# A change to a kernel

A Trainium2 kernel in raw Bass. Each change is traced through the code before it is run; then its result is given, and at the end why.

## The inputs

From the reference program:

~~~python
D_MODEL = 1024
BATCH = 1
SEQ = 256
DEPTH = 2
N_MIXERS = 4
ALPHA = (2 * DEPTH) ** 0.25
BETA = (8 * DEPTH) ** -0.25
LN_EPS = 1e-5
ML_HEADS = 4
ML_DV = D_MODEL // ML_HEADS
ML_DK = ML_DV // 2
ML_CHUNK = 64
ML_IN = 2 * ML_HEADS * ML_DK + 2 * D_MODEL + 4 * ML_HEADS
GLA_HEADS = 4
GLA_DK = D_MODEL // 2 // GLA_HEADS
GLA_DV = D_MODEL // GLA_HEADS
GLA_RANK = 16
GLA_TAU = 16.0
GLA_CHUNK = 32
GLA_IN = 2 * GLA_HEADS * GLA_DK + 2 * D_MODEL + 2 * GLA_RANK
LRU_WIDTH = D_MODEL
LRU_BLOCKS = 4
LRU_BW = LRU_WIDTH // LRU_BLOCKS
CONV_WIDTH = 4
LRU_C = 8.0
LRU_IN = 2 * LRU_WIDTH
MLA_HEADS = 8
MLA_NOPE = 128
MLA_ROPE = 64
MLA_DV = 128
MLA_Q_RANK = 384
MLA_KV_RANK = 256
MLA_IN = MLA_Q_RANK + MLA_KV_RANK + MLA_ROPE
ROPE_THETA = 10000.0
Q_BLOCK = 128
N_EXPERTS = 16
EXPERT_FF = 1024
CAPACITY_FACTOR = 2
N_MLSTM = (DEPTH - 0 + N_MIXERS - 1) // N_MIXERS
N_GLA = (DEPTH - 1 + N_MIXERS - 1) // N_MIXERS
N_LRU = (DEPTH - 2 + N_MIXERS - 1) // N_MIXERS
DEPTH_2 = 1
def setup_inputs(seed=0):
    out = dict(first_inputs(seed))
    for name, value in second_inputs(seed + 1).items():
        if name != "x":
            out[name + "_2"] = value
    return out
def setup_inputs(seed=0):
    import zlib
    import numpy as np
    out = dict(_drawn_inputs(seed))
    spreads = {}
    factors = {'mlstm_norm_g': 8.0,
     'gla_gate_b': 5.401,
     'gla_norm_g': 8.0,
     'attn_norm_2': 7.44,
     'ffn_norm_2': 3.907,
     'conv_b_2': 3.917,
     'final_norm_2': 2.865}
    for name, (base, spread) in spreads.items():
        noise = np.random.default_rng([zlib.crc32(name.encode()), seed]).standard_normal(out[name].shape)
        drawn = base * np.exp(spread * noise) if base else spread * noise
        out[name] = __import__('jax').numpy.asarray(drawn.astype(out[name].dtype))
    for name, factor in factors.items():
        out[name] = (out[name] * factor).astype(out[name].dtype)
    return out
~~~

## The kernel

This version passes the check below. Parts that the changes do not touch are left out, as marked.

~~~python
import math
from contextlib import ExitStack
import numpy as np
import concourse.bass as bass
from concourse import mybir
ALU = mybir.AluOpType
ACT = mybir.ActivationFunctionType
AX = mybir.AxisListType
F32 = mybir.dt.float32
U8 = mybir.dt.uint8
P = 128
S = 256
TT = S // P
D = 1024
KC = D // P
DEPTH = 2
ALPHA = (2 * DEPTH) ** 0.25
LN_EPS = 1e-5
RMS_EPS = 1e-6
BIG = 1e30
H = 4
DK = 128
DV = 256
VW = DV + 1
GLA_TAU = 16.0
RANK = 16
E = 16
CAP = 2 * S // E
EG = P // CAP
NG = E // EG
AH = 16
AD = 64
BUCKETS = 32
MAXDIST = 128
FF = 2816
FB = FF // P
UPT = FF // S
SLOTS = 8
TILE = 4096
TPE = 6
T_MLSTM = 0
T_MOE = [8, 112]
T_GLA = 104
T_QKV = 208
T_WO = 214
T_UP = 216
T_DOWN = T_UP + UPT
N_DOWN = (FB + 3) // 4
LEVELS = [64, 32, 16, 8, 4, 2, 1]
WROW = 3 * P
ROOM = 9600
ROOM_SLOTS = 2
ROOM_FREE = [T_MLSTM + 5, T_GLA + 5]
def ring_plan():
    slots, before = [], []
    last = {s: None for s in range(SLOTS)}
    for n in range(T_DOWN + N_DOWN):
        layer = next((i for i, base in enumerate(T_MOE) if base <= n < base + E * TPE), None)
        def freed(s):
            if s < SLOTS:
                return -1 if last[s] is None else last[s]
            had = last.get((layer, s))
            return ROOM_FREE[layer] + 0.5 if had is None else had
        s = min(range(SLOTS if layer is None else SLOTS + ROOM_SLOTS), key=freed)
        key = s if s < SLOTS else (layer, s)
        slots.append(s)
        before.append(last.get(key))
        last[key] = n
    return slots, before
SLOT_OF, TILE_BEFORE = ring_plan()
def constants():
# ... lines 72 to 74 left out
    after = np.where(i[:, None] > i[None, :], BIG, 0).astype(np.float32)
    before = np.where(i[:, None] < i[None, :], BIG, 0).astype(np.float32)
    slots = np.tile(np.arange(1, CAP + 1, dtype=np.float32), (P, 1))
    n = np.arange(DEPTH * E)
    logit_of = (i[:, None] % (DEPTH * E) == n[None, :]).astype(np.float32)
    main = np.concatenate([ident, flip, after, before, slots, logit_of], 1)
    masks = np.zeros((P, len(LEVELS), P), np.float32)
    for lv, L in enumerate(LEVELS):
        masks[:, lv] = (i[:, None] // L) == (i[None, :] // L ^ 1)
# ... lines 84 to 89 left out
    onehot = (np.arange(BUCKETS)[:, None] == bucket[None, :]).astype(np.float32)
    return main, masks.reshape(P, -1), onehot
def build(nc, t, out):
    with ExitStack() as ctx:
        build_in(nc, t, out, ctx)
def build_in(nc, t, out, ctx):
    def sem(name):
        return ctx.enter_context(nc.semaphore(name))
    def sbuf(name, cols, dt=F32):
        return ctx.enter_context(nc.sbuf_tensor(name, [P, cols], dt))
    ring = sbuf("weight_ring", SLOTS * TILE)
    consts = sbuf("consts", 4 * P + CAP + DEPTH * E)
    ident = consts[:, 0:P]
# ... lines 103 to 109 left out
    router_t = sbuf("router", DEPTH * KC * E)
    level_masks = sbuf("level_masks", 2 * len(LEVELS) * 64, U8)
    x_tok_t = sbuf("x_tok", TT * D)
    xT_t = sbuf("xT", KC * S)
# ... lines 114 to 124 left out
    def rooms(*sizes):
        at, got = 0, []
        for n in sizes:
            got.append(room[:, at:at + n])
            at += n
        assert at <= ROOM, at
        return got
    stats = small[:, 0:48].rearrange("p (n s) -> p n s", s=6)
    meanvar = small[:, 48:64].rearrange("p (n s) -> p n s", s=2)
# ... lines 134 to 164 left out
    gate_b_cols = small[:, 80:88]
    A = gb_t[:, :].rearrange("p (s h t) -> p s h t", s=TT, h=H)
    selg_t, aff_t, affT_t, work_t, picked_t, part_t, _ = rooms(S, 32, 256, 256, 256, S, 96)
    x_perm = acc_t[:, :].rearrange("p (t k n) -> p t k n", t=TT, k=KC)
    xin_t, exp_t = x_tok_t[:, 0:1024], x_tok_t[:, 1024:2048]
    sel_t, turned_t = xT_t[:, 0:1024], xT_t[:, 1024:1024 + 2 * S]
    hid, silu_g = xT_t[:, 1536:1536 + S], xT_t[:, 1792:1792 + S]
    xinT = xin_t.rearrange("p (k n) -> p k n", k=KC)
    sel = sel_t.rearrange("p (t n) -> p t n", t=TT)
    selg = selg_t.rearrange("p (t n) -> p t n", t=TT)
    hid_blocks = hid.rearrange("p (n k) -> p k n", k=KC)
    hidT = turned_t[:, 0:S].rearrange("p (k n) -> p k n", k=KC)
    selT = turned_t[:, S:2 * S]
    w_router = router_t[:, :].rearrange("p (k l n) -> p k l n", l=DEPTH, k=KC)
    aff = aff_t.rearrange("p (t e) -> p t e", t=TT)
    top8 = small[0:E, 160:192]
    row_max_r = small[:, 136:138]
    row_sum_r = small[:, 138:140]
    inv_sum_r = small[:, 140:142]
    aqk_t, av_t, prob_t, probT_t = rooms(16 * S, TT * D, 1536, 768)
    aqk = aqk_t.rearrange("p (n s) -> p n s", s=S)
    av = av_t.rearrange("p (t d) -> p t d", t=TT)
    probs = prob_t.rearrange("p (b n) -> p b n", b=4)
    probsT = probT_t.rearrange("p (b n) -> p b n", b=2)
    bias_flip = acc_t[:, :].rearrange("p (b h n) -> p b h n", b=2, h=4)
    neg_max = small[:, 192:200]
    prob_sum = small[:, 200:208]
    inv_prob = small[:, 208:216]
    rel_T = room[0:BUCKETS, 8900:8916]
    dist_hot = room[0:BUCKETS, 8400:8400 + S]
    bias_rows = room[0:AH, 8960:8960 + WROW]
    ffh_t, conv_t, convw_t, _ = rooms(FB * S, 2 * 1024, 4 * 2 * FB, 984)
    convrow_t = room[:, 8864:8864 + 4 * P]
    ffh = ffh_t.rearrange("p (n s) -> p n s", s=S)
    conv = conv_t.rearrange("p (b n s) -> p b n s", b=2, s=S)
    conv_cols = convw_t.rearrange("p (j n) -> p j n", j=4)
    conv_rows = convrow_t[0:2 * FB, :].rearrange("p (j n) -> p j n", j=4)
    square_sum = small[:, 156:158]
    half_squares = small[:, 244:248]
    PS = [ctx.enter_context(nc.psum_tensor(f"bank{i}", [P, 512], F32)) for i in range(8)]
    bias_dram = nc.dram_tensor("bias_rows_dram", (AH, WROW), F32, kind="Internal")
    landed = [sem(f"landed{i}") for i in range(SLOTS + ROOM_SLOTS)]
    tile_used = sem("tile_used")
    ident_landed = sem("ident_landed")
    const_landed = sem("const_landed")
    x_landed = [sem(f"x_landed{i}") for i in range(TT)]
    first_half_landed = sem("first_half_landed")
    small_landed = [sem(f"small_landed{i}") for i in range(6)]
    rows_landed = sem("rows_landed")
    gain_landed = sem("gain_landed")
    router_landed = sem("router_landed")
    ones_ready = sem("ones_ready")
    masks_ready = sem("masks_ready")
    tokens_ready = sem("tokens_ready")
    tr_done = sem("tr_done")
    tr_act, tr_dve = sem("tr_act"), sem("tr_dve")
    proj_act, proj_dve = sem("proj_act"), sem("proj_dve")
    piece_done = sem("piece_done")
    piece_out = sem("piece_out")
    gate_ready = sem("gate_ready")
    out_rows = sem("out_rows")
    var_ready = sem("var_ready")
    root_done = sem("root_done")
    x_sum = sem("x_sum")
    dve_seq, act_seq = sem("dve_seq"), sem("act_seq")
    zeros_ready = sem("zeros_ready")
    gates_zero = sem("gates_zero")
    gates_done = sem("gates_done")
    gates_biased = sem("gates_biased")
    gates_split = sem("gates_split")
    gate_soft = sem("gate_soft")
    gate_rows = sem("gate_rows")
    gate_columns = sem("gate_columns")
    gate_scalars = sem("gate_scalars")
    mb_done, scores_done = sem("mb_done"), sem("scores_done")
    spread_done = sem("spread_done")
    decay_done = sem("decay_done")
    weights_done = sem("weights_done")
    num_done = sem("num_done")
    head_out = sem("head_out")
    glr_done, glr_copied = sem("glr_done"), sem("glr_copied")
    glr_zero = sem("glr_zero")
    z_done, z_ready, z_soft = sem("z_done"), sem("z_ready"), sem("z_soft")
    b_ready = sem("b_ready")
    diffs_done = sem("diffs_done")
    decays_exp = sem("decays_exp")
    scaled_done = sem("scaled_done")
    prod_done = sem("prod_done")
    placed = sem("placed")
    diag_done, diag_placed = sem("diag_done"), sem("diag_placed")
    gla_out = sem("gla_out")
    logits_part, logits_copied = sem("logits_part"), sem("logits_copied")
    logits_done = sem("logits_done")
    router_max, aff_exp, aff_ready = (
        sem("router_max"), sem("aff_exp"), sem("aff_ready"))
    affT_done = sem("affT_done")
    slots_ready, slotsT_done = sem("slots_ready"), sem("slotsT_done")
    sel_ready = sem("sel_ready")
    alpha_x = sem("alpha_x")
    xin_done, xin_act, xin_dve = (
        sem("xin_done"), sem("xin_act"), sem("xin_dve"))
    selg_ready = sem("selg_ready")
    turned_copied = sem("turned_copied")
    exp_act, exp_dve = sem("exp_act"), sem("exp_dve")
    silu_done = sem("silu_done")
    hid_written, hid_done = sem("hid_written"), sem("hid_done")
    turned = sem("turned")
    comb_done = sem("comb_done")
    perm_ready, half_out, half_sum = sem("perm_ready"), sem("half_out"), sem("half_sum")
    relb_done, relb_copied, relb_stored = sem("relb_done"), sem("relb_copied"), sem("relb_stored")
    bias_landed = [sem("bias_landed0"), sem("bias_landed1")]
    s_done, max_done, probs_exp, p_ready = sem("s_done"), sem("max_done"), sem("probs_exp"), sem("p_ready")
    pt_done, pt_copied, o_done, o_copied = sem("pt_done"), sem("pt_copied"), sem("o_done"), sem("o_copied")
    convT_done, convT_copied = sem("convT_done"), sem("convT_copied")
    taps_done, conv_done, ff_silu, ff_ready = sem("taps_done"), sem("conv_done"), sem("ff_silu"), sem("ff_ready")
    last_half = sem("last_half")
    final_sum, final_square, final_total = sem("final_sum"), sem("final_square"), sem("final_total")
    final_root, final_rows = sem("final_root"), sem("final_rows")
    out_landed = sem("out_landed")
    def slot(n):
        s = SLOT_OF[n]
        if s < SLOTS:
            return ring[:, s * TILE:(s + 1) * TILE]
        at = ROOM - (SLOTS + ROOM_SLOTS - s) * TILE
        return room[:, at:at + TILE]
    def landings(n):
        twice = range(T_UP, T_DOWN)
        return 16 * sum(2 if m in twice else 1 for m in range(n + 1) if SLOT_OF[m] == SLOT_OF[n])
    def arrived(pe, n):
        pe.wait_ge(landed[SLOT_OF[n]], landings(n))
    class Chain:
        def __init__(self, eng, s):
            self.eng, self.s, self.n = eng, s, 0
        def link(self, ins):
            self.n += 1
            ins.then_inc(self.s, 1)
            self.eng.wait_ge(self.s, self.n)
    N_LEVELS = len(LEVELS) + 1
    def moved(ap, offset, *dims):
        return bass.AP(ap.tensor, ap.offset + offset, [ap.ap[0], *dims])
    U_X0, U_Y0, U_M0, U_X1, U_Y1, U_M1, U_ATT, U_FFN, U_OUT = range(9)
    def tokens_count(use, tt):
        if use == U_ATT:
            return TT * (use - 1) + 2 * (tt + 1)
        return TT * (use - 1 + (use >= U_ATT)) + tt + 1
    def taken(stage, i):
        return (0, 4, 6)[stage] + i + 1
    def pieces_before(layer):
        return 4 * layer
    HEAD_NORMS, LAYER_NORMS, RMS_NORMS = (0, 3), (1, 2, 4, 5), (6, 7, 8)
    def root_count(n, tt):
        if n in (LAYER_NORMS[3], RMS_NORMS[0]):
            return TT * LAYER_NORMS[3] + 2 * tt + (1 if n == LAYER_NORMS[3] else 2)
        return TT * n + tt + 1
    def var_count(n, tt):
        return TT * n + tt + 1
    block = ctx.enter_context(nc.Block())
    @block.sync
    def _(sp):
        def free(n):
            if TILE_BEFORE[n] is not None:
                sp.wait_ge(tile_used, TILE_BEFORE[n] + 1)
            elif SLOT_OF[n] >= SLOTS:
                sp.wait_ge(tokens_ready, tokens_count(U_Y0 if n < T_GLA else U_Y1, TT - 1))
        def load(n, src, dst=None):
            free(n)
            sp.dma_start(slot(n) if dst is None else dst, src).then_inc(landed[SLOT_OF[n]], 16)
        def columns(n, w, first, count):
            v = w.rearrange("(k p) n -> p k n", p=P)
            for j in range(count):
                load(n + j, v[:, :, first + 512 * j:first + 512 * (j + 1)],
                     slot(n + j).rearrange("p (k n) -> p k n", k=KC))
        def experts(layer):
            ws = [t[w][layer].rearrange("e (p r k) n -> e r p (k n)", p=P, k=4)
                  for w in ("moe_w_gate", "moe_w_up", "moe_w_down")]
            for i in range(E * TPE):
                e, c = divmod(i, TPE)
                load(T_MOE[layer] + i, ws[c // 2][e, c % 2])
        for tt in range(TT):
            sp.dma_start(x_tok[:, tt], t["x"][0, tt * P:(tt + 1) * P]).then_inc(x_landed[tt], 16)
            if tt == 0:
                sp.dma_start(ident, t["const_main"][:, 0:P]).then_inc(ident_landed, 16)
        w_in = t["mlstm_w_in"][0].rearrange("(k p) n -> p k n", p=P)
        for c, s_ in ((0, first_half_landed), (S, landed[0])):
            sp.dma_start(slot(0).rearrange("p (k n) -> p k n", k=KC)[:, :, c:c + S], w_in[:, :, c:c + S]
                         ).then_inc(s_, 16)
        columns(T_MLSTM + 1, t["mlstm_w_in"][0], 512, 1)
        sp.wait_ge(gates_zero, 1)
        sp.dma_start(wgate, w_in[:, :, 3072:3088]).then_inc(small_landed[0], 16)
        sp.dma_start(gate_bias[0:16], t["mlstm_gate_b"][0].rearrange("a b (c o) -> (a b c) o", o=1)
                     ).then_inc(small_landed[0], 16)
        sp.dma_start(rel_T, t["rel_bias_2"].rearrange("h b -> b h"), allow_slow_non_contiguous=True
                     ).then_inc(small_landed[1], 16)
        sp.dma_start(dist_hot, t["const_onehot"]).then_inc(small_landed[1], 16)
        sp.dma_start(consts[:, P:], t["const_main"][:, P:]).then_inc(const_landed, 16)
        columns(T_MLSTM + 2, t["mlstm_w_in"][0], 1024, 4)
        columns(T_MLSTM + 6, t["mlstm_w_out"][0], 0, 2)
        experts(0)
        columns(T_GLA, t["gla_w_in"][0], 2 * H * DK, 1)
        columns(T_GLA + 1, t["gla_w_in"][0], 0, 2)
        columns(T_GLA + 3, t["gla_w_in"][0], 2 * H * DK + 512, 3)
        columns(T_GLA + 6, t["gla_w_out"][0], 0, 2)
        experts(1)
        columns(T_QKV, t["w_qkv_2"][0], 2 * D, 1)
        columns(T_QKV + 1, t["w_qkv_2"][0], 0, 4)
        columns(T_QKV + 5, t["w_qkv_2"][0], 2 * D + 512, 1)
        columns(T_WO, t["w_o_2"][0], 0, 2)
        up = t["w_up_2"][0].rearrange("(k p) (h n) -> p k h n", p=P, h=2)
        for i in range(UPT):
            n = T_UP + i
            free(n)
            dst = slot(n).rearrange("p (k h n) -> p k h n", k=KC, h=2)
            for h in range(2):
                sp.dma_start(dst[:, :, h, :], up[:, :, h, S * i:S * (i + 1)]).then_inc(landed[SLOT_OF[n]], 16)
        down = t["w_down_2"][0].rearrange("(k p) n -> p k n", p=P)
        for i in range(N_DOWN):
            n = T_DOWN + i
            k = min(4, FB - 4 * i)
            load(n, down[:, 4 * i:4 * i + k, :], slot(n)[:, 0:k * D].rearrange("p (k n) -> p k n", k=k))
        for i in range(2 * TT):
            tt, c = i // 2, slice(512 * (i % 2), 512 * (i % 2 + 1))
            sp.wait_ge(final_rows, i + 1)
            sp.dma_start(out[0, tt * P:(tt + 1) * P, c], acc[:, tt, c]).then_inc(out_landed, 16)
        sp.wait_ge(out_landed, 16 * 2 * TT)
    @block.gpsimd
    def _(pool):
        def row(dst, src, s):
            pool.dma_start(dst, src.partition_broadcast(P)).then_inc(s, 16)
        def norm_rows(g, b):
            row(gain_row, g, rows_landed)
            row(bias_row, b, rows_landed)
# ... lines 396 to 401 left out
        nc.gpsimd.memset(bias_rows[:, S:WROW], -BIG).then_inc(ones_ready, 1)
        pool.wait_ge(landed[0], 16)
        masks_f32 = acc_t[:, 0:2 * len(LEVELS) * 64]
        pool.dma_start(masks_f32, t["const_masks"]).then_inc(small_landed[2], 16)
        row(ng_t[:, :], t["mlstm_norm_g"][0], gain_landed)
        for layer in range(DEPTH):
# ... lines 408 to 416 left out
        def output_gate(layer, part):
            pool.wait_ge(piece_out, pieces_before(layer) + (4 if layer else 0) + 2 + part)
            pool.wait_ge(gain_landed, 16 * (layer + 1))
            c = slice(512 * min(part, 1), 512 * min(part, 1) + 512)
            for i in (range(TT) if part == 0 else (part - 1,)):
                last = nc.gpsimd.tensor_tensor(gate[:, i, c], gate[:, i, c], ng_t[:, c], ALU.mult)
            last.then_inc(gate_ready, 1)
        def moe_small(layer, u_moe):
            for tt in range(TT):
                pool.wait_ge(tokens_ready, tokens_count(u_moe, tt))
                nc.gpsimd.tensor_copy(x_perm[:, tt], x_tok[:, tt].rearrange("p (n k) -> p k n", k=KC)
                                      ).then_inc(perm_ready, 1)
            norm_rows(t["ln_g"][layer, 1], t["ln_b"][layer, 1])
# ... lines 430 to 445 left out
        HS = H * S
# ... lines 447 to 479 left out
        for g in range(AH // 4):
            if g >= 2:
                pool.wait_ge(s_done, 4 * (g - 1))
            src = bass.AP(bias_dram, 4 * g * WROW, [[1, P], [WROW, 4], [1, S]])
            pool.dma_start(bias_flip[:, g % 2], src).then_inc(bias_landed[g % 2], 16)
    @block.tensor
    def _(pe):
        mm = nc.tensor.matmul
        turn = nc.tensor.transpose
        def keep_busy(n, bank, left=consts[:, 0:P], right=consts[:, 0:S]):
            for _ in range(n):
                mm(bank[:, 0:S], left, right, start=True, stop=True, skip_group_check=True)
        def turn_tile(src, use, i):
            if use == U_X0:
                pe.wait_ge(x_landed[i], 16)
# ... lines 495 to 497 left out
            for k in range(KC):
                last = turn(PS[2 * i + k // 4][:, (k % 4) * P:(k % 4 + 1) * P], src[:, i, k * P:(k + 1) * P], ident)
                if k % 4 == 3:
                    last.then_inc(tr_done, 1)
            pe.wait_ge(tr_act, 3 * use + 2 + i)
            if i == 1:
                pe.wait_ge(tr_dve, use + 1)
        def transposes(src, use, between=0):
            for i in range(TT):
                turn_tile(src, use, i)
                if i == 0:
                    keep_busy(between, PS[3])
        def project(n, stage, i, channel_tiles):
# ... lines 511 to 513 left out
            else:
                arrived(pe, n)
            w = slot(n).rearrange("p (k n) -> p k n", k=KC)
            if i >= 2:
                pe.wait_ge(proj_act, taken(stage, i - 2))
                pe.wait_ge(proj_dve, taken(stage, i - 2))
            if i in channel_tiles:
                for c in range(4):
                    if n == 0 and c == 2:
                        arrived(pe, n)
                    for k in range(KC):
                        last = mm(PS[b0 + c // 2][:, (c % 2) * S:(c % 2 + 1) * S], w[:, k, c * P:(c + 1) * P],
# ... lines 526 to 532 left out
        def piece(layer, n, p, bank, chunks=range(KC)):
            if p % 2 == 0 and chunks[0] == 0:
                arrived(pe, n)
            w = slot(n).rearrange("p (k n) -> p k n", k=KC)
            tt = p % 2
            for k in chunks:
                last = mm(bank[:, :], xT[:, k, tt * P:(tt + 1) * P], w[:, k, :],
                          start=(k == 0), stop=(k == KC - 1), skip_group_check=True)
            if chunks[-1] < KC - 1:
                return
            last.then_inc(piece_done, 1)
            if p % 2 == 1:
                pe.wait_ge(piece_done, pieces_before(layer) + p + 1)
                pe.sem_inc(tile_used, 1)
        def out_project(n, use=None):
            for j in range(2):
                if j == 1 or use is None:
                    arrived(pe, n + j)
                w = slot(n + j).rearrange("p (k n) -> p k n", k=KC)
                for tt in range(TT):
                    if j == 0 and use is not None:
                        turn_tile(acc, use, tt)
                        if tt == 0:
                            arrived(pe, n)
                    for k in range(KC):
                        last = mm(PS[4 + 2 * tt + j][:, :], xT[:, k, tt * P:(tt + 1) * P], w[:, k, :],
                                  start=(k == 0), stop=(k == KC - 1))
                    if j == 1 and tt == 0:
                        last.then_inc(out_rows, 1)
                last.then_inc(tile_used, 1)
        def mlstm():
# ... lines 564 to 567 left out
            pe.wait_ge(small_landed[1], 32)
            mm(PS[7][0:AH, 0:S], rel_T, dist_hot, start=True, stop=True).then_inc(relb_done, 1)
            pe.wait_ge(small_landed[0], 32)
            pe.wait_ge(gates_zero, 1)
            for k in range(KC):
                q = k % 4
                last = mm(PS[4][32 * q:32 * q + 32, 0:S], wgate_t[:, 16 * k:16 * k + 32], xT[:, k, :],
                          start=(k < 4), stop=(k >= 4), skip_group_check=True)
            last.then_inc(gates_done, 1)
            pe.wait_ge(gates_biased, 1)
            pe.wait_ge(const_landed, 16)
            for d in range(2):
                for kind in range(2):
                    c = 4 * (2 * d + kind)
                    last = mm(PS[5 + kind][0:H, d * S:(d + 1) * S], logit_of[:, c:c + H], gates_all,
                              start=True, stop=True)
            last.then_inc(gates_split, 1)
            for i in range(1, 4):
                project(T_MLSTM + i, 0, i, (0, 1))
                if i == 1:
                    pe.wait_ge(gate_rows, 1)
                    pe.wait_ge(relb_copied, 1)
                    for q, rows in enumerate((row_a, row_m)):
                        for d in range(2):
                            for tt in range(TT):
                                c = ((q * 2 + d) * 2 + tt) * H
                                last = turn(PS[7][:, c:c + H], rows[:, d * S + tt * P:d * S + (tt + 1) * P],
                                            ident[0:H, 0:H])
                    last.then_inc(gate_columns, 1)
# ... lines 597 to 600 left out
            def head_scores(h):
# ... lines 602 to 604 left out
                for d in range(2):
                    last = mm(PS[4][:, d * S:(d + 1) * S], pick, row_max[:, d * S:(d + 1) * S], start=True, stop=True)
                last.then_inc(mb_done, 1)
                if h >= 1:
                    pe.wait_ge(weights_done, h)
                for s in range(TT):
                    last = mm(PS[6][:, s * S:(s + 1) * S], kT[:, h * S + s * P:h * S + (s + 1) * P],
                              qT[:, h * S:(h + 1) * S], start=True, stop=True)
                last.then_inc(scores_done, 1)
            def head_sums(h):
# ... lines 615 to 626 left out
            def gate_piece(p, first, last):
                if p >= 2 and first == 0:
                    pe.wait_ge(piece_out, p - 1)
                piece(0, T_MLSTM + 4 + p // 2, p, PS[5 + 2 * (p % 2)], range(first, last))
# ... lines 631 to 645 left out
        def gla():
# ... lines 647 to 651 left out
            for k in range(KC):
                q = k % 4
                last = mm(PS[4][32 * q:32 * q + 32, 0:S], wglr[:, k, :], xT[:, k, :],
                          start=(k < 4), stop=(k >= 4), skip_group_check=True)
            last.then_inc(glr_done, 1)
            piece(1, T_GLA, 1, PS[1])
# ... lines 658 to 662 left out
            for n in range(2 * H):
                last = mm(PS[4 + n // 2][:, (n % 2) * S:(n % 2 + 1) * S],
                          gate_w_sb[:, n // H, (n % H) * P:(n % H + 1) * P], glrT, start=True, stop=True)
            last.then_inc(z_done, 1)
            project(T_GLA + 2, 1, 1, (0, 1))
# ... lines 668 to 672 left out
            for tt in range(TT):
                for h in range(H):
                    c = h * S + tt * P
                    last = mm(PS[2 + tt][:, h * P:(h + 1) * P], kT[:, c:c + P], qT[:, c:c + P], start=True, stop=True)
                last.then_inc(diag_done, 1)
            pe.wait_ge(diag_placed, 1)
            pe.wait_ge(z_ready, 1)
            def fill(first, last):
                while first < last:
                    n, k = 3 + first // KC, first % KC
                    stop = min(KC, k + last - first)
                    if k == 0 and n >= 5:
                        pe.wait_ge(piece_out, pieces_before(1) + n - 1)
                    piece(1, T_GLA + 3 + (n - 2) // 2, n, PS[2 + n % 2], range(k, stop))
                    first += stop - k
            for m in range(2 * N_LEVELS):
# ... lines 689 to 695 left out
                for c in range(2):
                    for h in (2 * x, 2 * x + 1):
                        tq = 1 - c if lv == 0 else c
                        at = (2 * c + h % 2) * P
                        last = mm(PS[x][:, at:at + P], qk_dec[:, 1, h * S + c * P:h * S + (c + 1) * P],
                                  qk_dec[:, 0, h * S + tq * P:h * S + (tq + 1) * P], start=True, stop=True)
                last.then_inc(prod_done, 1)
            pe.wait_ge(placed, 2 * N_LEVELS)
# ... lines 704 to 709 left out
                last.then_inc(gla_out, 1)
            keep_busy(10, PS[0])
            out_project(T_GLA + 6, U_Y1)
        def moe(layer, use):
            transposes(x_tok, use, 7)
            pe.wait_ge(router_landed, 16 * DEPTH)
            for k in range(KC):
                q = k % 4
                last = mm(PS[0][q * DEPTH * E:(q + 1) * DEPTH * E, 0:S],
                          w_router[:, k].rearrange("p l n -> p (l n)"), xT[:, k, :],
                          start=(k < 4), stop=(k >= 4), skip_group_check=True)
            last.then_inc(logits_part, 1)
            pe.wait_ge(logits_copied, layer + 1)
            for tt in range(TT):
                last = mm(PS[1][:, tt * E:(tt + 1) * E], part_t[:, tt * P:(tt + 1) * P],
                          logit_of[:, layer * E:(layer + 1) * E], start=True, stop=True)
            last.then_inc(logits_done, 1)
            keep_busy(2, PS[0])
            pe.wait_ge(aff_ready, layer + 1)
            for tt in range(TT):
                last = turn(PS[2][0:E, tt * P:(tt + 1) * P], aff[:, tt, :], ident)
            last.then_inc(affT_done, 1)
            keep_busy(11, PS[0])
            pe.wait_ge(slots_ready, layer + 1)
            for tt in range(TT):
                last = turn(PS[3][:, tt * E:(tt + 1) * E], picked_t[0:E, tt * P:(tt + 1) * P], ident[0:E, 0:E])
            last.then_inc(slotsT_done, 1)
            pe.wait_ge(sel_ready, 2 * layer + 1)
            base, n0, m0 = T_MOE[layer], E * layer, NG * layer
            pe.wait_ge(alpha_x, layer + 1)
            pe.wait_ge(perm_ready, TT * (layer + 1))
            def gather(g, quarter):
                for k in (2 * quarter, 2 * quarter + 1):
                    at = (2 * (quarter // 2) + k % 2) * P
                    for tt in range(TT):
                        last = mm(PS[quarter % 2][:, at:at + P], x_perm[:, tt, k, :],
                                  sel[:, tt, g * P:(g + 1) * P], start=(tt == 0), stop=(tt == TT - 1))
                last.then_inc(xin_done, 1)
            for e in range(E):
                g, j = divmod(e, EG)
                n, m = n0 + e, m0 + g
                def tile(c):
                    arrived(pe, base + TPE * e + c)
                    return slot(base + TPE * e + c).rearrange("p (k n) -> p k n", k=4)
                def up_products(c, r, bank):
                    if e == E - 1 and c == 2:
                        keep_busy(4, PS[0])
                    w = tile(c + r)
                    for k in range(4):
                        if j == 0 and c == 0 and k % 2 == 0:
                            pe.wait_ge(xin_dve if k else xin_act, 2 * m + r + 1)
                        for q in range(4):
                            last = mm(bank[q * CAP:(q + 1) * CAP, 0:S],
                                      xinT[:, 4 * r + k, j * CAP:(j + 1) * CAP],
                                      w[:, k, q * S:(q + 1) * S],
                                      start=(r == 0 and k == 0), stop=(r == 1 and k == 3),
                                      skip_group_check=True)
                    last.then_inc(tile_used, 1)
                if j == 0:
                    gather(g, 0)
                    gather(g, 1)
                pe.wait_ge(silu_done, n + 1)
                up_products(0, 0, PS[2])
                if j == 0:
                    gather(g, 2)
                    gather(g, 3)
                up_products(0, 1, PS[2])
                pe.wait_ge(hid_done, n + 1)
                for r in range(2):
                    up_products(2, r, PS[3])
                pe.wait_ge(selg_ready, n + 1)
                pe.wait_ge(silu_done, n + 2)
                for tt in range(TT):
                    last = turn(PS[2][:, S + tt * P:S + (tt + 1) * P], selg[:, tt], ident)
                last.then_inc(turned, 1)
                pe.wait_ge(hid_done, n + 2)
                for r in range(2):
                    if e == E - 1:
                        keep_busy(4, PS[3])
                    w = tile(4 + r)
                    for i in range(2):
                        for k in range(4):
                            last = mm(PS[i][k * CAP:(k + 1) * CAP, :], hidT[:, 4 * r + k, :],
                                      w[:, k, i * 512:(i + 1) * 512],
                                      start=(r == 0), stop=(r == 1), skip_group_check=True)
                        if r == 1 and i == 0:
                            last.then_inc(half_out, 1)
                    last.then_inc(tile_used, 1)
                pe.wait_ge(turned_copied, n + 1)
                pe.wait_ge(exp_act, n + 1)
                for tt in range(TT):
                    for i in range(2):
                        if tt == 0 and i == 1:
                            pe.wait_ge(exp_dve, n + 1)
                        last = mm(PS[4 + 2 * tt + i][:, :], selT[:, tt * P:(tt + 1) * P],
                                  exp_t[:, i * 512:(i + 1) * 512], start=False, stop=True,
                                  skip_group_check=True)
                        if e == E - 1 and i == 0:
                            last.then_inc(half_sum, 1)
                    last.then_inc(comb_done, 1)
        def attention():
            keep_busy(13, PS[0])
            for tt in range(TT):
                turn_tile(acc, U_ATT, tt)
                if tt == 0:
                    arrived(pe, T_QKV)
                w = slot(T_QKV).rearrange("p (k n) -> p k n", k=KC)
                for k in range(KC):
                    last = mm(PS[4 + tt][:, :], xT[:, k, tt * P:(tt + 1) * P], w[:, k, :],
                              start=(k == 0), stop=(k == KC - 1))
            last.then_inc(tile_used, 1)
            for i in range(1, 6):
                project(T_QKV + i, 2, i, range(1, 5))
            pe.wait_ge(proj_act, taken(2, 5))
            pe.wait_ge(proj_dve, taken(2, 5))
            def scores(pair):
                if pair >= 2:
                    pe.wait_ge(probs_exp, 2 * pair - 2)
                if pair % 2 == 0:
                    pe.wait_ge(bias_landed[(pair // 2) % 2], 16 * (pair // 4 + 1))
                heads = (2 * pair, 2 * pair + 1)
                for q0, q1, at, n in ((0, P, 0, P), (P, S, P, S)):
                    for h in heads:
                        mm(PS[2 + h % 4][:, at:at + n], flip, bias_flip[:, (h // 4) % 2, h % 4, S - n:S],
                           start=True, stop=False, skip_group_check=True)
                    for h in heads:
                        r = slice(AD * (h % 2), AD * (h % 2 + 1))
                        last = mm(PS[2 + h % 4][:, at:at + n], aqk[r, pair, q0:q1], aqk[r, 8 + pair, 0:n],
                                  start=False, stop=True, skip_group_check=True)
                        if q0 == P:
                            last.then_inc(s_done, 1)
            def turn_probs(h):
                pe.wait_ge(p_ready, h + 1)
                if h >= 2:
                    pe.wait_ge(pt_copied, h - 1)
                b, pr = PS[6 + h % 2], probs[:, h % 4]
                for c in range(3):
                    last = turn(b[:, c * P:(c + 1) * P], pr[:, c * P:(c + 1) * P], ident)
                last.then_inc(pt_done, 1)
            def values(pair):
# ... lines 850 to 852 left out
                for tt in range(TT):
                    for h in (2 * pair, 2 * pair + 1):
                        r = slice(AD * (h % 2), AD * (h % 2 + 1))
                        b, pT = PS[pair % 2], probsT[:, h % 2]
                        last = mm(b[r, tt * P:S], av[:, tt, h * AD:(h + 1) * AD],
                                  pT[:, 0:S] if tt == 0 else pT[:, S:S + P], start=(tt == 0), stop=(tt == 1),
                                  skip_group_check=True)
                        if tt == 1:
                            last.then_inc(o_done, 1)
# ... lines 862 to 872 left out
        def ffn():
            def up(n, bank_pair, tokens):
                w = slot(n).rearrange("p (k n) -> p k n", k=KC)
                for c in range(4):
                    at = (c % 2) * S
                    for k in range(KC):
                        last = mm(PS[bank_pair + c // 2][:, at + tokens.start:at + tokens.stop],
                                  w[:, k, c * P:(c + 1) * P], xT[:, k, tokens],
                                  start=(k == 0), stop=(k == KC - 1), skip_group_check=True)
                return last
            for tt in range(TT):
                turn_tile(acc, U_FFN, tt)
                if tt == 0:
                    arrived(pe, T_UP)
                last = up(T_UP, 0, slice(tt * P, (tt + 1) * P))
            last.then_inc(tile_used, 1)
            pe.wait_ge(small_landed[4], 64)
# ... lines 890 to 892 left out
            for i in range(1, UPT):
                n = T_UP + i
                arrived(pe, n)
                if i >= 3:
                    pe.wait_ge(conv_done, i - 2)
                up(n, 2 * (i % 3), slice(0, S)).then_inc(tile_used, 1)
            pe.wait_ge(conv_done, (UPT - 3) // 3 * 3 + 3)
            for i in range(N_DOWN):
                n = T_DOWN + i
                pe.wait_ge(ff_ready, min(2 * i + 2, UPT))
                arrived(pe, n)
                w = slot(n).rearrange("p (k n) -> p k n", k=4)
                ks = range(4 * i, min(4 * i + 4, FB))
                for tt in range(TT):
                    by_half = i == N_DOWN - 1 and tt == 1
                    for k, j in ([(k, j) for j in range(2) for k in ks] if by_half
                                 else [(k, j) for k in ks for j in range(2)]):
                        last = mm(PS[4 + 2 * tt + j][:, :], ffh[:, k, tt * P:(tt + 1) * P],
                                  w[:, k - 4 * i, j * 512:(j + 1) * 512], start=(k == 0), stop=(k == FB - 1))
                        if by_half and (k, j) == (FB - 1, 0):
                            last.then_inc(last_half, 1)
                    if i == N_DOWN - 1 and tt == 0:
                        last.then_inc(out_rows, 1)
                last.then_inc(tile_used, 1)
# ... lines 917 to 925 left out
    def _(act):
# ... lines 927 to 929 left out
        def copy_turned(use, tt):
            for b in ((0, 1), (2,))[tt]:
                act.wait_ge(tr_done, 4 * use + b + 1)
                half = 4 * (b % 2)
                f(xT[:, half:half + 4, tt * P:(tt + 1) * P], PS[b][:, :].rearrange("p (k n) -> p k n", k=4), ACT.Copy
                  ).then_inc(tr_act, 1)
        def copy_transposes(use):
            for tt in range(TT):
                copy_turned(use, tt)
# ... lines 939 to 954 left out
        def take_values(n, bank):
            act.wait_ge(piece_done, pieces_before(1) + n + 1)
            f(v_aug[:, n % 2, 2 * (n // 2):2 * (n // 2 + 1), 0:DV], bank[:, :].rearrange("p (h w) -> p h w", w=DV),
              ACT.Copy).then_inc(piece_out, 1)
        def take_gate(first, n, bank, fn):
            act.wait_ge(piece_done, first + n + 1)
            c = slice((n // 2) * 512, (n // 2 + 1) * 512)
            if n == 0:
                f(gate[:, 0, c], bank[:, :], ACT.Copy).then_inc(piece_out, 1)
            elif n >= 2:
                f(gate[:, n % 2, c], bank[:, :], fn).then_inc(piece_out, 1)
            else:
                act.wait_ge(piece_out, first + n)
                f(gate[:, 0, c], gate[:, 0, c], fn)
                f(gate[:, 1, c], bank[:, :], fn).then_inc(piece_out, 1)
        def root(norm, tt, heads=1):
            c = slice(tt * heads, (tt + 1) * heads)
            act.wait_ge(var_ready, var_count(norm, tt))
            f(deviation[:, c], meanvar[:, c, 1], ACT.Sqrt, bias=ln_eps).then_inc(root_done, 1)
        def roots(norm, heads=1):
            for tt in range(TT):
                root(norm, tt, heads)
# ... lines 977 to 1053 left out
        def moe(layer, use):
# ... lines 1055 to 1068 left out
            for e in range(E):
                g, j = divmod(e, EG)
                n, m = n0 + e, m0 + g
                if j == 0:
                    for half in range(2):
                        act.wait_ge(xin_done, 4 * m + 2 * half + 1)
                        f(xin_t[:, 512 * half:512 * half + S], PS[0][:, S * half:S * (half + 1)], ACT.Copy
                          ).then_inc(xin_act, 1)
                act.wait_ge(tile_used, base + TPE * e + 2)
                act.wait_ge(hid_done, n + 1)
                f(silu_g, PS[2][:, 0:S], ACT.Silu).then_inc(silu_done, 1)
# ... lines 1080 to 1091 left out
        def rms_root(u, tt):
            c, r = slice(tt, tt + 1), slice(2 + tt, 3 + tt)
            act.wait_ge(x_sum, TT * u + tt + 1)
            link(f(acc[:, tt], x_tok[:, tt], ACT.Square, accum_out=square_sum[:, c]))
            f(deviation[:, r], square_sum[:, c], ACT.Sqrt, scale=1.0 / D, bias=rms_eps).then_inc(root_done, 1)
# ... lines 1097 to 1101 left out
            def exps(h):
                act.wait_ge(max_done, h + 1)
                if h >= 4:
                    act.wait_ge(pt_done, h - 3)
                b, c = PS[2 + h % 4], 2 * (h % 4)
                f(probs[:, h % 4, 0:P], b[:, 0:P], ACT.Exp, bias=neg_max[:, c:c + 1],
                  accum_out=prob_sum[:, c:c + 1])
                f(probs[:, h % 4, P:P + S], b[:, P:P + S], ACT.Exp, bias=neg_max[:, c + 1:c + 2],
                  accum_out=prob_sum[:, c + 1:c + 2]).then_inc(probs_exp, 1)
# ... lines 1111 to 1120 left out
        def ffn():
# ... lines 1122 to 1127 left out
            def taps(i):
                act.wait_ge(tile_used, T_UP + i + 1)
                if i >= 2:
                    act.wait_ge(ff_ready, i - 1)
                for c in range(4):
                    n = 2 * i + c % 2 + FB * (c // 2)
                    last = f(conv[:, i % 2, c], PS[2 * (i % 3) + c // 2][:, (c % 2) * S:(c % 2 + 1) * S],
                             ACT.Identity, scale=conv_cols[:, 2, n:n + 1], bias=conv_cols[:, 3, n:n + 1])
                last.then_inc(taps_done, 1)
# ... lines 1137 to 1152 left out
        def final_deviation(tt):
            act.wait_ge(final_total, tt + 1)
            f(deviation[:, 2 + tt:3 + tt], square_sum[:, tt:tt + 1], ACT.Sqrt, scale=1.0 / D, bias=rms_eps
              ).then_inc(final_root, 1)
# ... lines 1157 to 1164 left out
    def _(dve):
# ... lines 1166 to 1168 left out
        def copy_transposes(use):
            dve.wait_ge(tr_done, 4 * use + 4)
            v.tensor_copy(xT[:, 4:8, P:S], PS[3][:, :].rearrange("p (k n) -> p k n", k=4)).then_inc(tr_dve, 1)
        def take_projection(stage, n, i):
# ... lines 1173 to 1186 left out
            last.then_inc(proj_dve, 1)
        def head_norm(layer, tt, src):
            n0 = tt * H
            dve.wait_ge(root_done, root_count(HEAD_NORMS[layer], tt))
# ... lines 1191 to 1200 left out
            last.then_inc(tokens_ready, 1)
        def layer_norm(use, tt, first_half_done=False):
            halves = [PS[4 + 2 * tt][:, :], PS[5 + 2 * tt][:, :]]
            for j in ((1,) if first_half_done else (0, 1)):
# ... lines 1205 to 1222 left out
            def add(tt, j):
                return v.scalar_tensor_tensor(PS[4 + 2 * tt + j][:, :], x_tok[:, tt, j * 512:(j + 1) * 512], ALPHA,
                                              PS[4 + 2 * tt + j][:, :], ALU.mult, ALU.add)
# ... lines 1226 to 1248 left out
            def along(ap, d):
                r = ap[:, d * S:(d + 1) * S]
                return r if d == 0 else r[:, ::-1]
# ... lines 1252 to 1274 left out
            def weigh(h):
                dve.wait_ge(decay_done, h + 1)
                dve.wait_ge(scores_done, h + 1)
                w, sc = decay[:, h % 2], PS[6]
                for d, c, n, q in ((0, 0, 256, 0), (0, 256, 128, 384), (1, 0, 128, 0), (1, 128, 256, 256)):
                    last = v.tensor_tensor(w[:, d, c:c + n], w[:, d, c:c + n], sc[:, q:q + n], ALU.mult)
                last.then_inc(weights_done, 1)
# ... lines 1282 to 1345 left out
            def scale(m):
                x = m % 2
                if m >= 2:
                    dve.wait_ge(prod_done, m - 1)
                for w in range(2):
                    dve.wait_ge(decays_exp, 2 * m + w + 1)
                    c = w * H * S + 512 * x
                    v.tensor_tensor(qk_dec[:, w, 512 * x:512 * (x + 1)], qkT_t[:, c:c + 512],
                                    PS[4 + 2 * x + w][:, :], ALU.mult).then_inc(scaled_done, 1)
# ... lines 1355 to 1381 left out
                def out_of(h):
                    return PS[4 + 2 * tt + h // 2][:, (h % 2) * DV:(h % 2 + 1) * DV]
# ... lines 1384 to 1394 left out
        def rms(u, tt, gain):
            n = 2 + tt
            dve.wait_ge(root_done, root_count(RMS_NORMS[u], tt))
            link(v.reciprocal(inv_spread[:, n:n + 1], deviation[:, n:n + 1]))
            if tt == 0:
                dve.wait_ge(*((gain_landed, 48), (rows_landed, 32 * 4 + 16), (gain_landed, 64))[u])
            v.scalar_tensor_tensor(acc[:, tt], x_tok[:, tt], inv_spread[:, n:n + 1], gain,
                                   ALU.mult, ALU.mult).then_inc(tokens_ready, 1)
        def moe(layer, use):
            copy_transposes(use)
            dve.wait_ge(logits_done, layer + 1)
            v.tensor_reduce(row_max_r, PS[1][:, 0:TT * E].rearrange("p (t e) -> p t e", t=TT), AX.X, ALU.max,
                            negate=True).then_inc(router_max, 1)
            dve.wait_ge(aff_exp, layer + 1)
            link(v.reciprocal(inv_sum_r, row_sum_r))
# ... lines 1410 to 1432 left out
            for e in range(E):
# ... lines 1434 to 1447 left out
                dve.wait_ge(silu_done, n + 2)
                dve.wait_ge(tile_used, base + TPE * e + 4)
                v.tensor_tensor(hid, silu_g, PS[3][:, 0:S], ALU.mult).then_inc(hid_written, 1)
                dve.wait_ge(hid_written, n + 1)
                v.transpose(hidT, hid_blocks).then_inc(hid_done, 1)
                dve.wait_ge(tile_used, base + TPE * e + 6)
                dve.wait_ge(comb_done, 2 * n + 1)
                v.tensor_copy(exp_t[:, 512:1024], PS[1][:, :]).then_inc(exp_dve, 1)
# ... lines 1456 to 1464 left out
        def add_to_stream(u, n, gain):
            for tt in range(TT):
                if tt == 0:
                    dve.wait_ge(out_rows, u + 2)
                else:
                    dve.wait_ge(tile_used, n + 1)
                for j in range(2):
                    dst = x_tok[:, tt, j * 512:(j + 1) * 512]
                    last = v.tensor_tensor(dst, dst, PS[4 + 2 * tt + j][:, :], ALU.add)
                last.then_inc(x_sum, 1)
                dve.wait_ge(x_sum, TT * u + tt + 1)
                rms(u, tt, gain)
# ... lines 1477 to 1480 left out
            def maxima(h):
                dve.wait_ge(s_done, h + 1)
                b, c = PS[2 + h % 4], 2 * (h % 4)
                v.tensor_reduce(neg_max[:, c:c + 1], b[:, 0:P], AX.X, ALU.max, negate=True)
                v.tensor_reduce(neg_max[:, c + 1:c + 2], b[:, P:P + S], AX.X, ALU.max, negate=True
                                ).then_inc(max_done, 1)
            def divide(h):
                dve.wait_ge(probs_exp, h + 1)
                c, pr = 2 * (h % 4), probs[:, h % 4]
                link(v.reciprocal(inv_prob[:, c:c + 2], prob_sum[:, c:c + 2]))
                v.tensor_scalar(pr[:, 0:P], pr[:, 0:P], inv_prob[:, c:c + 1], None, ALU.mult)
                v.tensor_scalar(pr[:, P:P + S], pr[:, P:P + S], inv_prob[:, c + 1:c + 2], None, ALU.mult
                                ).then_inc(p_ready, 1)
# ... lines 1494 to 1508 left out
        def copy_heads(pair):
            dve.wait_ge(o_done, 2 * pair + 2)
            v.tensor_copy(xT[:, pair, :], PS[pair % 2][:, 0:S]).then_inc(o_copied, 1)
# ... lines 1512 to 1514 left out
            def convolve(i):
                dve.wait_ge(taps_done, i + 1)
                for back in (1, 2):
                    for c in range(4):
                        n = 2 * i + c % 2 + FB * (c // 2)
                        u = PS[2 * (i % 3) + c // 2][:, (c % 2) * S:(c % 2 + 1) * S - back]
                        dst = conv[:, i % 2, c, back:S]
                        last = v.scalar_tensor_tensor(dst, u, conv_cols[:, 2 - back, n:n + 1], dst, ALU.mult, ALU.add)
                    if back == 1:
                        link(last)
                last.then_inc(conv_done, 1)
# ... lines 1526 to 1535 left out
            def add(tt, j):
                c = slice(512 * j, 512 * (j + 1))
                v.tensor_tensor(x_tok[:, tt, c], x_tok[:, tt, c], PS[4 + 2 * tt + j][:, :], ALU.add
                                ).then_inc(final_sum, 1)
            def total(tt):
                dve.wait_ge(final_square, 2 * tt + 2)
                v.tensor_tensor(square_sum[:, tt:tt + 1], half_squares[:, 2 * tt:2 * tt + 1],
                                half_squares[:, 2 * tt + 1:2 * tt + 2], ALU.add).then_inc(final_total, 1)
            def scale(tt, j):
                c = slice(512 * j, 512 * (j + 1))
                v.scalar_tensor_tensor(acc[:, tt, c], x_tok[:, tt, c], inv_spread[:, 2 + tt:3 + tt], ng_t[:, c],
                                       ALU.mult, ALU.mult).then_inc(final_rows, 1)
# ... lines 1548 to 1572 left out
_INS = ["x", "mlstm_w_in", "mlstm_gate_b", "mlstm_norm_g", "mlstm_w_out", "gla_w_in", "gla_gate_w",
# ... lines 1574 to 1576 left out
def kernel(**inputs):
# ... lines 1578 to 1583 left out
    tensors = {name: nc.dram_tensor(f"in_{name}", a.shape, mybir.dt.from_np(a.dtype), kind="ExternalInput").ap()
               for name, a in arrays.items()}
    out = nc.dram_tensor("out_x", (1, S, D), F32, kind="ExternalOutput").ap()
# ... lines 1587 to 1590 left out
~~~

## The check

Each version is built for the chip and then run in the instruction-level simulator with its race detector on. The run must end, and the outputs must be finite and agree with the reference within bounds. A version can fail by a data race, a semaphore race, a deadlock, NaN or inf, wrong values, a read of memory that it has not written, or a refusal by the build. The simulator fills memory that was never written with NaN and refuses most reads of bytes that still belong to an earlier tile.

## Change 1, to the kernel above

~~~diff
--- before.py
+++ after.py
@@ -204,6 +204,7 @@
     PS = [ctx.enter_context(nc.psum_tensor(f"bank{i}", [P, 512], F32)) for i in range(8)]
     bias_dram = nc.dram_tensor("bias_rows_dram", (AH, WROW), F32, kind="Internal")
     landed = [sem(f"landed{i}") for i in range(SLOTS + ROOM_SLOTS)]
+    first_rows_landed = [sem(f"first_rows_landed{i}") for i in range(SLOTS + ROOM_SLOTS)]
     tile_used = sem("tile_used")
     ident_landed = sem("ident_landed")
     const_landed = sem("const_landed")
@@ -290,6 +291,9 @@
     def landings(n):
         twice = range(T_UP, T_DOWN)
         return 16 * sum(2 if m in twice else 1 for m in range(n + 1) if SLOT_OF[m] == SLOT_OF[n])
+    def first_rows_arrived(pe, n):
+        same = [m for base in T_MOE for m in range(base, base + E * TPE) if SLOT_OF[m] == SLOT_OF[n] and m <= n]
+        pe.wait_ge(first_rows_landed[SLOT_OF[n]], 16 * len(same))
     def arrived(pe, n):
         pe.wait_ge(landed[SLOT_OF[n]], landings(n))
     class Chain:
@@ -339,7 +343,10 @@
                   for w in ("moe_w_gate", "moe_w_up", "moe_w_down")]
             for i in range(E * TPE):
                 e, c = divmod(i, TPE)
-                load(T_MOE[layer] + i, ws[c // 2][e, c % 2])
+                n, src = T_MOE[layer] + i, ws[c // 2][e, c % 2]
+                free(n)
+                sp.dma_start(slot(n)[:, 0:2 * D], src[:, 0:2 * D]).then_inc(first_rows_landed[SLOT_OF[n]], 16)
+                sp.dma_start(slot(n)[:, 2 * D:], src[:, 2 * D:]).then_inc(landed[SLOT_OF[n]], 16)
         for tt in range(TT):
             sp.dma_start(x_tok[:, tt], t["x"][0, tt * P:(tt + 1) * P]).then_inc(x_landed[tt], 16)
             if tt == 0:
@@ -749,7 +756,7 @@
                 g, j = divmod(e, EG)
                 n, m = n0 + e, m0 + g
                 def tile(c):
-                    arrived(pe, base + TPE * e + c)
+                    first_rows_arrived(pe, base + TPE * e + c)
                     return slot(base + TPE * e + c).rearrange("p (k n) -> p k n", k=4)
                 def up_products(c, r, bank):
                     if e == E - 1 and c == 2:
@@ -758,6 +765,8 @@
                     for k in range(4):
                         if j == 0 and c == 0 and k % 2 == 0:
                             pe.wait_ge(xin_dve if k else xin_act, 2 * m + r + 1)
+                        if k == 2:
+                            arrived(pe, base + TPE * e + c + r)
                         for q in range(4):
                             last = mm(bank[q * CAP:(q + 1) * CAP, 0:S],
                                       xinT[:, 4 * r + k, j * CAP:(j + 1) * CAP],
@@ -789,6 +798,8 @@
                     w = tile(4 + r)
                     for i in range(2):
                         for k in range(4):
+                            if i == 0 and k == 2:
+                                arrived(pe, base + TPE * e + 4 + r)
                             last = mm(PS[i][k * CAP:(k + 1) * CAP, :], hidT[:, 4 * r + k, :],
                                       w[:, k, i * 512:(i + 1) * 512],
                                       start=(r == 0), stop=(r == 1), skip_group_check=True)
~~~

### Trace

**1. The diff, hunk by hunk.**
- Semaphores: adds `first_rows_landed`, a list of `SLOTS + ROOM_SLOTS` = 10.
- Helper: `first_rows_arrived(pe, n)` waits for 16 × the number of expert tiles m ≤ n, over both layers, with the same `SLOT_OF`.
- SP `experts`: one load of [128, 4096] becomes `free(n)`, a DMA of columns 0:2048 onto `first_rows_landed[slot]`, and a DMA of columns 2048: onto `landed[slot]`.
- PE `tile(c)`: waits for the first half instead of the whole tile.
- PE `up_products`: at k == 2 adds `arrived(pe, base + TPE*e + c + r)`.
- PE down product: at i == 0, k == 2 adds `arrived(pe, base + TPE*e + 4 + r)`.

**2. Shapes of the two halves.** `D` is 1024 and `TILE` 4096. The source comes from `rearrange("e (p r k) n -> e r p (k n)", p=P, k=4)`; 1024 rows = 128 × 2 × 4, so each `ws[...][e, r]` is [128, 4096], with k and n contiguous. `src[:, 0:2 * D]` is [128, 2048] and matches `slot(n)[:, 0:2*D]`; the rest is again 2048 columns. The two writes are disjoint and cover the slot, 8 KiB per partition each. Both sides are fp32, so there is no cast on the SP queue. Partitions are outermost, and the descriptor counts are far below the 65,535 limit.

**3. Which k lies in which half?** PE views the slot as `"p (k n) -> p k n", k=4`, so k has columns 1024k to 1024k+1023. k = 0 and 1 fill 0:2048; k = 2 and 3 fill 2048:4096. No slice in n crosses a k row: `w[:, k, q*S:(q+1)*S]` ends at 1024, and `w[:, k, i*512:(i+1)*512]` too. The boundary of the wait agrees with that of the DMA.

**4. Gate and up products.** For e = 0, c = 0, r = 0, PE calls `tile(0)`, waits for the first rows of tile 8, and runs k = 0, 1. At k = 2 the `xin_dve` wait comes first, then `arrived(pe, 8)`. No matmul of k = 2 stands before that wait, since the `for q` loop follows it. For r = 1 the tile index is `base + TPE*e + c + r` = 9, the same that `tile(c + r)` uses. For c = 2 the indices are 10 and 11. At e = 7, layer 0, c = 2, r = 1: 8 + 42 + 3 = 53 on both lines. At e = 15 the `keep_busy(4, PS[0])` only reads `consts` and precedes the tile. Every read is covered.

**5. Down product.** The loop is i outer, k inner. With i = 0, k = 0 and 1 need the first half; k = 2 waits for the second. With i = 1, k starts at 0 again, after both waits. The index `base + TPE*e + 4 + r` equals that in `tile(4 + r)`. At the last expert of layer 1: 112 + 90 + 4 + 1 = 207, just under `T_QKV` = 208. Covered.

**6. Do the counts of `landed` still hold?** `landings(n)` adds 16 for each tile of the slot, 32 for those in `range(T_UP, T_DOWN)`. An expert tile still gives `landed` exactly one increment of 16, from its second DMA. So later tiles of other kinds, such as `T_GLA` or `T_QKV`, find the old sums. Tile 0 splits onto `first_half_landed` and `landed[0]` as before.

**7. Do the counts of `first_rows_landed` hold?** Only `experts` increments it. The helper lists m in `range(8, 104)` and `range(112, 208)` with equal `SLOT_OF` and m ≤ n. Non-expert tiles in between are skipped, matching the producer. First trip: 104 tiles are not counted, only the one expert tile in that slot, so 16 is expected and 16 arrives. Step correction: the first trip's count is simply one tile, n = 8 itself, since tiles 0 to 7 are outside both ranges. Slots 8 and 9 have separate `last` keys per layer but one semaphore number; the sum over both layers is then right, as it is in `landings`.

**8. Could two DMAs in flight share a semaphore?** The Trainium skill's page on DMA warns that partial increments of a later DMA can fill an earlier wait. The halves of one tile use different semaphores. The next tile in the slot goes through `free`, `sp.wait_ge(tile_used, TILE_BEFORE[n] + 1)`. PE increments `tile_used` with the tile's last matmul, issued after both the first-rows wait and `arrived`. Hence both semaphores have reached their full values and been waited for before either is incremented again. For the first layer-1 use of a room slot, `free` waits on `tokens_ready` at `U_Y1`, which follows all of layer 0's experts. Ordered.

**9. Could a half overwrite live data?** `free(n)` stands before both DMAs on SP, and SP executes its waits in program order. `tile_used` is attached to a matmul, and the page on TensorE says matmuls complete in program order, so the reads of the old tile are over. The second half needs no wait of its own.

**10. Deadlock?** Both DMAs are issued without a wait between them. PE's new waits at k = 2 need only the second DMA of a tile already issued or about to be. SP can be blocked only on an earlier tile's use, which does not depend on the new one. No cycle appears.

**11. Other readers and PSUM.** ACT and DVE wait on `tile_used`, whose increments are unchanged in number and place. `pool.wait_ge(landed[0], 16)` concerns tile 0. Matmul order, start flags and banks do not change. Parts of `moe` on the other engines are left out; the printed lines show them using `tile_used` and not the ring.

**12. Semaphore total.** The visible list counts 125 before; with ten more it is 135, below the 256 of the core. No SBUF is added. Names in `experts` (`n`, `src`) are local.

**13. Weighing.** The riskiest access is the read of `w[:, 2]` while the second half may still be landing. `if k == 2: arrived(...)` closes it in the up products, and the matching line at i == 0 closes it in the down product. Reuse of the semaphores is closed by `free` through `tile_used`. No fault was found, so the forecast is that the version passes.

Verdict before the run: it passes the check (chance of passing: 94 in 100).

### Result

The version passed the check. It also gave the right result on a Trainium2 chip.

## Why change 1 passed

A near version failed with a semaphore race:

~~~text
SemaphoreRace: PE (I-1269) waits for semaphore $100 landed0 >= 32, which can be met by SP (I-71) (incremented it to 32) and also by SP (I-72) (incremented it to 48): on hardware the wait may pass after either.
~~~

From that version to this one:

~~~diff
--- before.py
+++ after.py
@@ -205,4 +205,5 @@
     bias_dram = nc.dram_tensor("bias_rows_dram", (AH, WROW), F32, kind="Internal")
     landed = [sem(f"landed{i}") for i in range(SLOTS + ROOM_SLOTS)]
+    first_rows_landed = [sem(f"first_rows_landed{i}") for i in range(SLOTS + ROOM_SLOTS)]
     tile_used = sem("tile_used")
     ident_landed = sem("ident_landed")
@@ -289,9 +290,11 @@
         return room[:, at:at + TILE]
     def landings(n):
-        def twice(m):
-            return T_UP <= m < T_DOWN or any(base <= m < base + E * TPE for base in T_MOE)
-        return 16 * sum(2 if twice(m) else 1 for m in range(n + 1) if SLOT_OF[m] == SLOT_OF[n])
-    def arrived(pe, n, first_half=False):
-        pe.wait_ge(landed[SLOT_OF[n]], landings(n) - (16 if first_half else 0))
+        twice = range(T_UP, T_DOWN)
+        return 16 * sum(2 if m in twice else 1 for m in range(n + 1) if SLOT_OF[m] == SLOT_OF[n])
+    def first_rows_arrived(pe, n):
+        same = [m for base in T_MOE for m in range(base, base + E * TPE) if SLOT_OF[m] == SLOT_OF[n] and m <= n]
+        pe.wait_ge(first_rows_landed[SLOT_OF[n]], 16 * len(same))
+    def arrived(pe, n):
+        pe.wait_ge(landed[SLOT_OF[n]], landings(n))
     class Chain:
         def __init__(self, eng, s):
@@ -343,7 +346,6 @@
                 n, src = T_MOE[layer] + i, ws[c // 2][e, c % 2]
                 free(n)
-                for h in range(2):
-                    rows = slice(2 * h * D, 2 * (h + 1) * D)
-                    sp.dma_start(slot(n)[:, rows], src[:, rows]).then_inc(landed[SLOT_OF[n]], 16)
+                sp.dma_start(slot(n)[:, 0:2 * D], src[:, 0:2 * D]).then_inc(first_rows_landed[SLOT_OF[n]], 16)
+                sp.dma_start(slot(n)[:, 2 * D:], src[:, 2 * D:]).then_inc(landed[SLOT_OF[n]], 16)
         for tt in range(TT):
             sp.dma_start(x_tok[:, tt], t["x"][0, tt * P:(tt + 1) * P]).then_inc(x_landed[tt], 16)
@@ -755,5 +757,5 @@
                 n, m = n0 + e, m0 + g
                 def tile(c):
-                    arrived(pe, base + TPE * e + c, first_half=True)
+                    first_rows_arrived(pe, base + TPE * e + c)
                     return slot(base + TPE * e + c).rearrange("p (k n) -> p k n", k=4)
                 def up_products(c, r, bank):
~~~

The riskiest point is PE's early read of an expert tile. `tile(c)` now waits for columns 0:2048 only, while the DMA of the other 2048 may still be in flight. That wait means "first half landed" because the halves, which no wait orders, count on different semaphores: `.then_inc(first_rows_landed[SLOT_OF[n]], 16)` and `.then_inc(landed[SLOT_OF[n]], 16)`. `if k == 2:` and `if i == 0 and k == 2:` then wait through `arrived` before columns 2048 onwards are read.

The near version put both halves on `landed` and waited for `landings(n) - (16 if first_half else 0)`. `ring_plan` gives tile 8 slot 0 after tile 0, so `landed0` stands at 16 and the first-half wait is 16 + 32 - 16 = 32. The message names that wait, met by I-71 (to 32) or I-72 (to 48); these are likely tile 8's two halves. The rule is in the message and in the Trainium skill's DMA page: a later DMA's writes are not ordered after those of an earlier DMA still in flight, and a later one's partial increments can fill an earlier one's count.

Reuse by the slot's next tile is closed by `free(n)`: it waits for `tile_used`, which PE raises after both waits. A room slot's first use in layer 1 is held by `tokens_ready` at `U_Y1`.

The trace in hindsight. The forecast was right. Step 8 decided it: it asked whether two DMAs in flight share a semaphore, the near version's fault, and closed it for both the halves and slot reuse.

Step 4 is false in "only reads `consts`": `keep_busy` also writes `bank[:, 0:S]`, here PS[0]. Step 10 is false in "SP can be blocked only on an earlier tile's use": `free` also waits on `tokens_ready` for a room slot, as step 8 says, and SP waits on `gates_zero` and `final_rows`. Step 9's "`tile_used` is attached to a matmul" does not hold for every tile: `piece` raises it with `pe.sem_inc(tile_used, 1)`, after `pe.wait_ge(piece_done, ...)` has confirmed the matmuls, so its conclusion stands. Step 7's "104 tiles are not counted" is wrong: 8 tiles (0 to 7) precede tile 8; it corrects itself.

Step 12's 125 and 135 recount correctly. Step 11 rested partly on left-out `moe` lines. The result settles the deadlock and count doubts.

To carry over. When one load is split into two DMAs so that a consumer can start on the first part, check that the parts increment different semaphores, or that the second part's increments are ordered after the first part's or after the wait that counts them. Check too that the next load's increments of each semaphore are ordered after the earlier wait on it or after the increments which that wait counts.
